# Overflow expert jobs: issuing the down-projection weight loads from the GpSimd queue instead of the sync queue

A Trainium2 kernel in raw Bass, reviewed for correctness before it was run.

## The reference

~~~python
import jax, jax.numpy as jnp
from jax import lax
import numpy as np
D_MODEL = 1024
BATCH = 1
SEQ = 256
DEPTH = 2
EPS = 1e-6
HEAD_DIM = 64
ROPE_THETA = 10000.0
BLOCK = 128
SWA_HEADS = 8
SWA_KV_HEADS = 2
SWA_WINDOW = BLOCK
DSA_HEADS = 8
DSA_KV_HEADS = 2
IDX_HEADS = 4
IDX_DIM = 64
DSA_TOPK = 256
RET_HEADS = 4
RET_KEY_DIM = 64
RET_VAL_DIM = 128
RET_CHUNK = 128
POOL_WINDOWS = (2, 4, 8, 16)
POOL_GROUP_DIM = 128
N_BRANCH = 4
BRANCH_WIDTH = 512
MEM_LEN = 256
X_HEADS = 4
X_HEAD_DIM = D_MODEL // X_HEADS
D_FF = (7 * D_MODEL) // 2
N_EXPERTS = 8
TOP_K = 2
IN_SIZES = (
    SWA_HEADS * HEAD_DIM, SWA_KV_HEADS * HEAD_DIM, SWA_KV_HEADS * HEAD_DIM,
    DSA_HEADS * HEAD_DIM, DSA_KV_HEADS * HEAD_DIM, DSA_KV_HEADS * HEAD_DIM,
    IDX_HEADS * IDX_DIM, IDX_DIM, IDX_HEADS,
    RET_HEADS * RET_KEY_DIM, RET_HEADS * RET_KEY_DIM, RET_HEADS * RET_VAL_DIM, RET_HEADS * RET_VAL_DIM,
    len(POOL_WINDOWS) * POOL_GROUP_DIM,
    N_BRANCH * D_MODEL,
)
D_IN = sum(IN_SIZES)
kernel_name = "hybrid_gated_parallel_mixer_block"
def rms_norm(x, g):
    xf = x.astype(jnp.float32)
    y = xf * lax.rsqrt(jnp.mean(xf * xf, axis=-1, keepdims=True) + EPS)
    return (y * g.astype(jnp.float32)).astype(x.dtype)
def rope_tables(positions):
    inv = 1.0 / (ROPE_THETA ** (jnp.arange(0, HEAD_DIM, 2, dtype=jnp.float32) / HEAD_DIM))
    ang = positions.astype(jnp.float32)[..., None] * inv
    return jnp.cos(ang)[:, :, None, :], jnp.sin(ang)[:, :, None, :]
def apply_rope(x, cos, sin):
    x1, x2 = jnp.split(x.astype(jnp.float32), 2, axis=-1)
    return jnp.concatenate([x1 * cos - x2 * sin, x2 * cos + x1 * sin], axis=-1).astype(x.dtype)
def sliding_window_attention(q, k, v, sink):
    B, T, Hq, Dh = q.shape
    Hkv = k.shape[2]
    G = Hq // Hkv
    nb = T // BLOCK
    qb = q.reshape(B, nb, BLOCK, Hkv, G, Dh)
    kb = k.reshape(B, nb, BLOCK, Hkv, Dh)
    vb = v.reshape(B, nb, BLOCK, Hkv, Dh)
    prev = lambda z: jnp.concatenate([jnp.zeros_like(z[:, :1]), z[:, :-1]], axis=1)
    kw = jnp.concatenate([prev(kb), kb], axis=2)
    vw = jnp.concatenate([prev(vb), vb], axis=2)
    s = jnp.einsum("bnqhgd,bnkhd->bnhgqk", qb, kw).astype(jnp.float32) * (Dh ** -0.5)
    qi = jnp.arange(BLOCK)[:, None] + BLOCK
    ki = jnp.arange(2 * BLOCK)[None, :]
    rel = qi - ki
    band = (rel >= 0) & (rel < SWA_WINDOW)
    blk = jnp.arange(nb)[:, None, None]
    mask = band[None] & ((blk > 0) | (ki >= BLOCK)[None])
    s = jnp.where(mask[None, :, None, None], s, -jnp.inf)
    sk = sink.astype(jnp.float32).reshape(Hkv, G)[None, None, :, :, None, None]
    m = jnp.maximum(jnp.max(s, axis=-1, keepdims=True), sk)
    p = jnp.exp(s - m)
    p = p / (jnp.sum(p, axis=-1, keepdims=True) + jnp.exp(sk - m))
    o = jnp.einsum("bnhgqk,bnkhd->bnqhgd", p.astype(v.dtype), vw)
    return o.reshape(B, T, Hq * Dh)
def dsa_attention(q, k, v, q_idx, k_idx, w_idx):
    B, T, Hq, Dh = q.shape
    Hkv = k.shape[2]
    G = Hq // Hkv
    nb = T // BLOCK
    n_sel = min(DSA_TOPK, T // 4)
    to_blocks = lambda z: jnp.moveaxis(z.reshape(B, nb, BLOCK, *z.shape[2:]), 1, 0)
    gather = jax.vmap(lambda table, idx: table[idx])
    key_pos = jnp.arange(T)
    def one_block(args):
        q_b, qi_b, wi_b, start = args
        t = start + jnp.arange(BLOCK)
        logits = jnp.einsum("bqhd,bsd->bqhs", qi_b, k_idx).astype(jnp.float32) * (IDX_DIM ** -0.5)
        score = jnp.einsum("bqhs,bqh->bqs", jax.nn.relu(logits), wi_b.astype(jnp.float32))
        causal = key_pos[None, :] <= t[:, None]
        score = jnp.where(causal[None], score, -jnp.inf)
        _, idx = lax.top_k(score, n_sel)
        valid = idx <= t[None, :, None]
        k_sel = gather(k, idx)
        v_sel = gather(v, idx)
        qg = q_b.reshape(B, BLOCK, Hkv, G, Dh)
        s = jnp.einsum("bqhgd,bqkhd->bqhgk", qg, k_sel).astype(jnp.float32) * (Dh ** -0.5)
        s = jnp.where(valid[:, :, None, None, :], s, -jnp.inf)
        p = jax.nn.softmax(s, axis=-1)
        o = jnp.einsum("bqhgk,bqkhd->bqhgd", p.astype(v.dtype), v_sel)
        return o.reshape(B, BLOCK, Hq * Dh)
    starts = jnp.arange(nb, dtype=jnp.int32) * BLOCK
    out = lax.map(one_block, (to_blocks(q), to_blocks(q_idx), to_blocks(w_idx), starts))
    return jnp.moveaxis(out, 0, 1).reshape(B, T, Hq * Dh)
def retention(q, k, v, g):
    B, T, H, Dk = q.shape
    Dv = v.shape[-1]
    C = RET_CHUNK
    nc = T // C
    f32 = jnp.float32
    log_gamma = jnp.log1p(-(2.0 ** (-5.0 - jnp.arange(H, dtype=f32))))
    pos = jnp.arange(C, dtype=f32)
    rel = pos[:, None] - pos[None, :]
    decay = jnp.where(rel >= 0, jnp.exp(log_gamma[:, None, None] * jnp.maximum(rel, 0.0)), 0.0)
    q_decay = jnp.exp(log_gamma[:, None] * (pos + 1.0))[None, :, :, None]
    k_decay = jnp.exp(log_gamma[:, None] * (C - 1.0 - pos))[None, :, :, None]
    chunk_decay = jnp.exp(log_gamma * C)[None, :, None, None]
    to_chunks = lambda z: z.astype(f32).reshape(B, nc, C, H, z.shape[-1]).transpose(1, 0, 3, 2, 4)
    qc, kc, vc = to_chunks(q), to_chunks(k * (Dk ** -0.5)), to_chunks(v)
    def step(state, inp):
        qb, kb, vb = inp
        inner = jnp.einsum("bhnm,bhmv->bhnv", jnp.einsum("bhnd,bhmd->bhnm", qb, kb) * decay, vb)
        cross = jnp.einsum("bhnd,bhdv->bhnv", qb, state) * q_decay
        state = state * chunk_decay + jnp.einsum("bhmd,bhmv->bhdv", kb * k_decay, vb)
        return state, inner + cross
    state0 = jnp.zeros((B, H, Dk, Dv), f32)
    _, out = lax.scan(step, state0, (qc, kc, vc))
    out = out.transpose(1, 0, 3, 2, 4).reshape(B, T, H, Dv)
    out = out * lax.rsqrt(jnp.mean(out * out, axis=-1, keepdims=True) + EPS)
    return (jax.nn.silu(g.astype(f32)) * out.reshape(B, T, H * Dv)).astype(v.dtype)
def multiscale_pool(u, pool_w, pool_scale):
    B, T, _ = u.shape
    G = len(POOL_WINDOWS)
    uf = u.astype(jnp.float32).reshape(B, T, G, POOL_GROUP_DIM)
    csum = jnp.cumsum(uf, axis=1)
    t = jnp.arange(T)
    pooled = []
    for gi, w in enumerate(POOL_WINDOWS):
        c = csum[:, :, gi]
        lag = jnp.pad(c, ((0, 0), (w, 0), (0, 0)))[:, :T]
        cnt = jnp.minimum(t + 1, w).astype(jnp.float32)[None, :, None]
        pooled.append((c - lag) / cnt)
    pooled = jnp.stack(pooled, axis=2)
    y = jnp.einsum("btgc,gcd->btgd", pooled - uf, pool_w.astype(jnp.float32))
    return (y.reshape(B, T, G * POOL_GROUP_DIM) * pool_scale.astype(jnp.float32)).astype(u.dtype)
def token_mixer(h, cos, sin, w_in, sink, w_branch, w_out, pool_w, pool_scale):
    B, T, _ = h.shape
    proj = h @ w_in
    splits = np.cumsum(IN_SIZES)[:-1].tolist()
    (a_q, a_k, a_v, b_q, b_k, b_v, i_q, i_k, i_w,
     r_q, r_k, r_v, r_g, p_u, gates) = jnp.split(proj, splits, axis=-1)
    heads = lambda z, n: z.reshape(B, T, n, -1)
    rope = lambda z: apply_rope(z, cos, sin)
    o_a = sliding_window_attention(rope(heads(a_q, SWA_HEADS)), rope(heads(a_k, SWA_KV_HEADS)),
                                   heads(a_v, SWA_KV_HEADS), sink)
    o_b = dsa_attention(rope(heads(b_q, DSA_HEADS)), rope(heads(b_k, DSA_KV_HEADS)),
                        heads(b_v, DSA_KV_HEADS), rope(heads(i_q, IDX_HEADS)),
                        rope(i_k[:, :, None, :])[:, :, 0], i_w * (IDX_HEADS ** -0.5))
    o_c = retention(rope(heads(r_q, RET_HEADS)), rope(heads(r_k, RET_HEADS)),
                    heads(r_v, RET_HEADS), r_g)
    o_d = multiscale_pool(p_u, pool_w, pool_scale)
    branches = jnp.stack([o_a, o_b, o_c, o_d], axis=2)
    up = jnp.einsum("btnc,ncd->btnd", branches, w_branch)
    gate = jax.nn.sigmoid(gates.reshape(B, T, N_BRANCH, D_MODEL).astype(jnp.float32)).astype(h.dtype)
    merged = jnp.sum(gate * up, axis=2)
    return merged @ w_out
def memory_cross_attention(h, m, w_xq, w_xkv, w_xo):
    B, T, _ = h.shape
    M = m.shape[1]
    q = (h @ w_xq).reshape(B, T, X_HEADS, X_HEAD_DIM)
    k, v = jnp.split(m @ w_xkv, 2, axis=-1)
    k = k.reshape(B, M, X_HEADS, X_HEAD_DIM)
    v = v.reshape(B, M, X_HEADS, X_HEAD_DIM)
    s = jnp.einsum("bthd,bmhd->bhtm", q, k).astype(jnp.float32) * (X_HEAD_DIM ** -0.5)
    p = jax.nn.softmax(s, axis=-1)
    o = jnp.einsum("bhtm,bmhd->bthd", p.astype(v.dtype), v).reshape(B, T, X_HEADS * X_HEAD_DIM)
    return o @ w_xo
def swiglu(h, w_gu, w_down):
    g, u = jnp.split(h @ w_gu, 2, axis=-1)
    return (jax.nn.silu(g) * u) @ w_down
def moe_ffn(h, router_w, w_gu, w_down):
    logits = (h @ router_w).astype(jnp.float32)
    top_val, top_idx = lax.top_k(logits, TOP_K)
    top_w = jax.nn.softmax(top_val, axis=-1)
    gate = jnp.sum(jax.nn.one_hot(top_idx, N_EXPERTS, dtype=jnp.float32) * top_w[..., None], axis=-2)
    gate = gate.astype(h.dtype)
    out = jnp.zeros_like(h)
    for e in range(N_EXPERTS):
        out = out + gate[..., e:e + 1] * swiglu(h, w_gu[e], w_down[e])
    return out
def setup_inputs(seed: int = 0) -> dict:
    key = jax.random.key(seed)
    ks = jax.random.split(key, 24)
    f32 = jnp.float32
    n_dense = (DEPTH + 1) // 2
    n_moe = DEPTH // 2
    n_pool = len(POOL_WINDOWS)
    xw = X_HEADS * X_HEAD_DIM
    def dense(k, shape, fan_in):
        return jax.random.normal(k, shape, f32) * (fan_in ** -0.5)
    def gain(k, shape, scale=0.02):
        return 1.0 + scale * jax.random.normal(k, shape, f32)
    return {
        "x": jax.random.normal(ks[0], (BATCH, SEQ, D_MODEL), f32),
        "mem": jax.random.normal(ks[1], (BATCH, MEM_LEN, D_MODEL), f32),
        "positions": jnp.arange(SEQ, dtype=jnp.int32)[None, :]
        + jax.random.randint(ks[2], (BATCH, 1), 0, 1024, dtype=jnp.int32),
        "norm_mix": gain(ks[3], (DEPTH, D_MODEL)),
        "w_in": dense(ks[4], (DEPTH, D_MODEL, D_IN), D_MODEL),
        "attn_sink": 0.5 * jax.random.normal(ks[5], (DEPTH, SWA_HEADS), f32),
        "w_branch": dense(ks[6], (DEPTH, N_BRANCH, BRANCH_WIDTH, D_MODEL), BRANCH_WIDTH),
        "w_out": dense(ks[7], (DEPTH, D_MODEL, D_MODEL), D_MODEL),
        "pool_w": dense(ks[8], (DEPTH, n_pool, POOL_GROUP_DIM, POOL_GROUP_DIM), POOL_GROUP_DIM),
        "pool_scale": gain(ks[9], (DEPTH, n_pool * POOL_GROUP_DIM), 0.1),
        "norm_cross": gain(ks[10], (DEPTH, D_MODEL)),
        "norm_mem": gain(ks[11], (DEPTH, D_MODEL)),
        "w_xq": dense(ks[12], (DEPTH, D_MODEL, xw), D_MODEL),
        "w_xkv": dense(ks[13], (DEPTH, D_MODEL, 2 * xw), D_MODEL),
        "w_xo": dense(ks[14], (DEPTH, xw, D_MODEL), xw),
        "norm_ffn": gain(ks[15], (DEPTH, D_MODEL)),
        "dense_w_gu": dense(ks[16], (n_dense, D_MODEL, 2 * D_FF), D_MODEL),
        "dense_w_down": dense(ks[17], (n_dense, D_FF, D_MODEL), D_FF),
        "router_w": dense(ks[18], (n_moe, D_MODEL, N_EXPERTS), D_MODEL),
        "moe_w_gu": dense(ks[19], (n_moe, N_EXPERTS, D_MODEL, 2 * D_FF), D_MODEL),
        "moe_w_down": dense(ks[20], (n_moe, N_EXPERTS, D_FF, D_MODEL), D_FF),
        "norm_final": gain(ks[21], (D_MODEL,)),
    }
def reference(x, mem, positions, norm_mix, w_in, attn_sink, w_branch, w_out, pool_w, pool_scale,
              norm_cross, norm_mem, w_xq, w_xkv, w_xo, norm_ffn, dense_w_gu, dense_w_down,
              router_w, moe_w_gu, moe_w_down, norm_final):
    cos, sin = rope_tables(positions)
    for layer in range(DEPTH):
        h = rms_norm(x, norm_mix[layer])
        x = x + token_mixer(h, cos, sin, w_in[layer], attn_sink[layer], w_branch[layer],
                            w_out[layer], pool_w[layer], pool_scale[layer])
        h = rms_norm(x, norm_cross[layer])
        m = rms_norm(mem, norm_mem[layer])
        x = x + memory_cross_attention(h, m, w_xq[layer], w_xkv[layer], w_xo[layer])
        h = rms_norm(x, norm_ffn[layer])
        if layer % 2 == 0:
            x = x + swiglu(h, dense_w_gu[layer // 2], dense_w_down[layer // 2])
        else:
            x = x + moe_ffn(h, router_w[layer // 2], moe_w_gu[layer // 2], moe_w_down[layer // 2])
    return rms_norm(x, norm_final)
_drawn_inputs = setup_inputs
def setup_inputs(seed=0):
    import zlib
    import numpy as np
    out = dict(_drawn_inputs(seed))
    spreads = {}
    factors = {'attn_sink': 4.372, 'norm_cross': 2.667, 'norm_final': 2.747}
    for name, (base, spread) in spreads.items():
        noise = np.random.default_rng([zlib.crc32(name.encode()), seed]).standard_normal(out[name].shape)
        drawn = base * np.exp(spread * noise) if base else spread * noise
        out[name] = __import__('jax').numpy.asarray(drawn.astype(out[name].dtype))
    for name, factor in factors.items():
        out[name] = (out[name] * factor).astype(out[name].dtype)
    return out
~~~

## The kernel before

This version passed the check below.

Parts that the change does not touch are left out, as marked.

~~~python
import math
from contextlib import ExitStack
import numpy as np
import concourse.bass as bass
from concourse import mybir
F32 = mybir.dt.float32
F32R = mybir.dt.float32r
I32 = mybir.dt.int32
U32 = mybir.dt.uint32
ALU = mybir.AluOpType
ACT = mybir.ActivationFunctionType
AX = mybir.AxisListType
P = 128
EPS = 1e-6
ROPE_THETA = 10000.0
HEAD_DIM = 64
N_SEL = 64
NEG = -1.0e30
TAKEN = -3.0e38
TWO_PI = 2.0 * math.pi
PI2_A = 6.28125
PI2_B = 4059 / 2.0 ** 21
PI2_C = TWO_PI - PI2_A - PI2_B
TRIG_SINES = 4
TRIG_DECAY = 8
TRIG_REDUCED = 19
ROUTE_FIRST = 3
ROUTE_MEMBER = 10
ROUTE_COUNTED = 15
NO_SLOT = 1000.0
CAP = 96
GROUP = 32
GROUPS_X = CAP // GROUP
STRIPS = P // GROUP
ROUTE_IDS = 6
LIGHT = 4
JOB_ORDER = (0, 4, 1, 5, 2, 6, 3, 7)
SCATTER_AT = (1, 3)
FIRST_KEY = 8192.0
TURNED = [f"x{w}{n}" for w in "kq" for n in range(4)]
SLOTS = 6
CYCLE = 6
LEAD = 5
RING = 32768
UNIT = 512
XUNITS = 2
XW = [2048, 1536]
ROWS = 4
UP_TAIL = 3
# ... lines 50 to 80 left out
class Signal:
    def __init__(self, sem, steps):
        self.sem, self.steps = sem, list(steps)
    def at(self, turn, step):
        return turn * len(self.steps) + (self.steps.index(step) + 1)
GROUPS = ["a0", "a1", "b0", "b1"]
def plan_job():
# ... lines 88 to 125 left out
def build(nc, x_in, mem_in, positions, norm_mix, w_in, attn_sink, w_branch, w_out, pool_w, pool_scale,
          norm_cross, norm_mem, w_xq, w_xkv, w_xo, norm_ffn, dense_w_gu, dense_w_down, router_w,
          moe_w_gu, moe_w_down, norm_final, out):
    DEPTH, D = norm_mix.shape
    T = x_in.shape[1]
    NT = T // P
    KD = D // P
    E, F = moe_w_down.shape[1], moe_w_down.shape[2]
    UNITS = F // UNIT
    JOBS_MAX = E + ROUTE_IDS
    assert NT == 2 and KD == 8 and UNITS == 7 and E == 8 and DEPTH == 2
    CHUNKS, ORDER = plan_chunks()
    CH = {c.name: c for c in CHUNKS}
    DENSE = plan_dense(UNITS)
    JOB = plan_job()
    OFFSETS, FREED_BY = plan_ring(JOB, E)
    SPARE_OFFSETS, SPARE_FREED_BY = plan_spare(JOB)
    UNIT_BLOCKS = 6
    MIX_BLOCKS = len(ORDER)
    FFN_BLOCKS = UNITS * UNIT_BLOCKS
    LAYER_BLOCKS = MIX_BLOCKS + FFN_BLOCKS
    assert len(DENSE) == FFN_BLOCKS and sum(XW) == F and max(XW) <= 4 * UNIT
    assert RING >= (2 * SLOTS * 4 + 16) * UNIT
    assert MIX_BLOCKS % CYCLE == 0 and FFN_BLOCKS % CYCLE == 0 and CYCLE == SLOTS
    SMALL = [small_uses(layer) for layer in range(DEPTH)]
    small_bank = [{name: i % 4 for i, name in enumerate(uses)} for uses in SMALL]
    ctx = ExitStack()
    with ctx:
        def sb(name, shape, dt=F32):
            return ctx.enter_context(nc.sbuf_tensor(name, shape, dt))
        def sb_shared(name, shape, low_name, low_shape):
            with nc.sbuf_tensor(name, shape, F32) as plain:
                pass
            return plain, sb(low_name, low_shape, F32R)
        def sem(name):
            return ctx.enter_context(nc.semaphore(name))
# ... lines 162 to 164 left out
        with nc.sbuf_tensor("ring", [P, RING], F32) as ring:
# ... lines 166 to 220 left out
        def view(area, lo, *shape):
            n = int(np.prod(shape))
            names = "abcd"[:len(shape)]
            pat = f"p ({' '.join(names)}) -> p {' '.join(names)}"
            return area[:, lo:lo + n].rearrange(pat, **dict(zip(names, shape)))
# ... lines 226 to 273 left out
        slot_now = sb("slot_now", [P, 2, NT, 2])
        route_i = sb("route_i", [P, E + ROUTE_IDS + 1], I32)
        N_MORE = E + ROUTE_IDS
        gain_rows = area_b[0:16, 1024:1024 + P]
# ... lines 278 to 285 left out
        bank = [ctx.enter_context(nc.psum_tensor(f"bank{i}", [P, 512], F32)) for i in range(8)]
# ... lines 287 to 312 left out
        block_used = sem("block_used")
        expert_landed = [sem(f"expert_landed{i}") for i in range(len(JOB))]
        expert_used = sem("expert_used")
        up_halved = sem("up_halved")
        small_full = Signal(sem("small_full"), [f"{l} {s}" for l in range(DEPTH) for s in SMALL[l]])
# ... lines 318 to 346 left out
        ROPE_CHUNKS = ["idx", "bq", "kv", "aq", "rqk"]
# ... lines 348 to 409 left out
        def expert_buffer(j, o):
            at = OFFSETS[j][o] if isinstance(j, int) and j < E else SPARE_OFFSETS[o]
            return ring[:, at:at + block_floats(JOB[o])]
        def expert_in(j):
            return (j + 1) * 16
        def before_experts(lo, hi):
# ... lines 416 to 422 left out
            return max(needs)
        def expert_done(j, o):
            return j * len(JOB) + o + 1
        def rows_of(strip):
            return slice(strip * GROUP, (strip + 1) * GROUP)
        G0, U0, D0, D1 = 0, 8, 16, 20
        PICKS_AT = D0 + 1
        def turned_view(buffer, b):
# ... lines 431 to 439 left out
        PLANNED = ([(0, c, i) for c, i in ORDER] + [("dense", step, None) for step in DENSE]
                   + [(1, c, i) for c, i in ORDER])
        EXPERTS_BASE = (LAYER_6 + MIX_6, 0)
        def chunk_source(name, i, layer):
# ... lines 444 to 454 left out
            if name.startswith("gate"):
                branch, half = "ABCD".index(name[4]), int(name[5])
                return w1(w_in, 3908 + branch * 1024 + half * 512, 512)
            if name.startswith("up"):
                branch, half = "ABCD".index(name[2]), int(name[3])
                return w_branch[layer, branch, :, half * 512:(half + 1) * 512].rearrange("(k p) n -> p k n", p=P)
            if name in TURNED:
                lo = int(name[-1]) * 256
                return {"k": w_xkv, "q": w_xq}[name[1]][layer, :, lo:lo + 256].rearrange("(k p) n -> p k n", p=P)
            lo = int(name[-1]) * 512
            return w1({"out": w_out, "xkv": w_xkv, "xo": w_xo}[name[:-1]], lo, 512)
        def gu_source(w, e, unit, which, i):
            col = unit * UNIT + which * F
            return w[bass.ds(e, 1), i * 512:(i + 1) * 512, bass.ds(col, UNIT)].rearrange(
                "a (k p) n -> p (a k) n", p=P)
        def down_source(w, e, unit, half):
            return w[bass.ds(e, 1), bass.ds(unit * UNIT, UNIT), half * 512:(half + 1) * 512].rearrange(
                "a (k p) n -> p (a k) n", p=P)
        def expert_source(e, o):
            which, at = JOB[o]
            if which == "d":
                rows = P * ROWS
                return moe_w_down[0, bass.ds(e, 1), at * rows:(at + 1) * rows, :].rearrange("a (p k) n -> p (a k) n", k=ROWS)
            col = "gu".index(which) * F
            return moe_w_gu[0, bass.ds(e, 1), at * P:(at + 1) * P, col:col + F].rearrange("a p n -> p (a n)")
        block = ctx.enter_context(nc.Block())
        def bank_sem(layer, name):
# ... lines 482 to 509 left out
        def normed_at(layer, g):
            return layer * len(GROUPS) + GROUPS.index(g) + 1
        @block.sync
        def _(sp):
# ... lines 514 to 518 left out
            def load_expert(e, o, j):
                buffer = expert_buffer(j, o)
                if not isinstance(j, int):
                    if SPARE_FREED_BY[o] is None:
                        sp.wait_ge(expert_used, expert_done(j - 1, len(JOB) - 1))
                    else:
                        sp.wait_ge(expert_used, expert_done(j, SPARE_FREED_BY[o]))
                elif FREED_BY[j][o] is None:
                    sp.wait_ge(block_used, before_experts(OFFSETS[j][o], OFFSETS[j][o] + block_floats(JOB[o])))
                else:
                    sp.wait_ge(expert_used, expert_done(*FREED_BY[j][o]))
                if JOB[o][0] == "d":
                    sp.dma_start(buffer.rearrange("p (k n) -> p k n", n=D), expert_source(e, o)).then_inc(expert_landed[o], 16)
                else:
                    sp.dma_start(buffer, expert_source(e, o)).then_inc(expert_landed[o], 16)
            def load_planned(n):
# ... lines 535 to 541 left out
                elif c.name[:3] in ("upA", "upB"):
                    branch, half = "ABCD".index(c.name[2]), int(c.name[3])
                    rows = w_branch[layer, branch, :, half * 512:(half + 1) * 512].rearrange("(g m d) n -> g d m n", g=2, d=64)
                    sp.wait_ge(block_used, number((0, n)) + 1)
                    sp.dma_start(raw[0:64, n % SLOTS, :, :], rows[0]).then_inc(raw_landed[n % SLOTS], 16)
                    sp.dma_start(raw[64:128, n % SLOTS, :, :], rows[1]).then_inc(up_landed[half], 16)
                elif c.name == "kv":
                    load_block((0, n), chunk_source("kv", i, layer), 256)
                    sp.dma_start(raw[:, n % SLOTS, :, 256:512], chunk_source("kv second", i, layer)).then_inc(kv_landed[i], 16)
                elif c.name in TURNED:
                    sp.wait_ge(block_used, number((0, n)) + 1)
                    sp.dma_start(turned_view(raw, (0, n)), chunk_source(c.name, i, layer)).then_inc(raw_landed[n % SLOTS], 16)
                else:
                    load_block((0, n), chunk_source(c.name, i, layer), c.n)
            start(gain_rows[:, :], norm_mix.rearrange("l (k p) -> (l k) p", p=P), gains_landed)
            first_block = chunk_source("pu", 0, 0)
            def load_x(part, first, last):
                start(x[:, :, first:last], x_in[0, :, first:last].rearrange("(t p) d -> p t d", p=P), x_landed[part])
            load_x(0, 0, 256)
            start(raw[:, 0, 0:2, :], first_block[:, 0:2, :], first_landed)
            load_x(1, 256, 512)
            start(raw[:, 0, 2:4, :], first_block[:, 2:4, :], raw_landed[0])
            load_x(2, 512, 1024)
            load_planned(1)
            load_planned(2)
            load_planned(3)
            load_planned(4)
            start(tok[:, :, :], mem_in[0].rearrange("(t p) d -> p t d", p=P), mem_landed)
            start(pw[:, :, :], pool_w[0].rearrange("g c d -> c g d"), pool_w_landed)
            load_planned(5)
            start(rw[:, :, :], router_w[0].rearrange("(k p) e -> p k e", p=P))
            start(sink_sb[:, :, :], attn_sink.rearrange("(a l) h -> a l h", a=1).broadcast_to([P, DEPTH, 8]))
            for n in range(6, LAYER_BLOCKS):
                load_planned(n)
            start(pw[:, :, :], pool_w[1].rearrange("g c d -> c g d"), pool_w_landed)
            for n in range(LAYER_BLOCKS, LAYER_BLOCKS + MIX_BLOCKS):
                load_planned(n)
            opening = [o for o in range(len(JOB)) if FREED_BY[0][o] is None]
            opening.sort(key=lambda o: before_experts(OFFSETS[0][o], OFFSETS[0][o] + block_floats(JOB[o])))
            for o in opening + list(range(len(opening), D0)):
                load_expert(0, o, 0)
            sp.wait_ge(routed, 1)
            for j in range(1, E):
                rank = JOB_ORDER[j]
                e = sp.value_load(route_i[0:1, rank:rank + 1], min_val=0, max_val=E - 1)
                for o in range(D0):
                    load_expert(e, o, j)
            n_more = sp.value_load(route_i[0:1, N_MORE:N_MORE + 1], min_val=0, max_val=ROUTE_IDS)
            with sp.If(n_more > 0):
                with sp.Fori(0, n_more) as k:
                    e = sp.value_load(route_i[0:1, bass.ds(k + E, 1)], min_val=0, max_val=E - 1)
                    for o in range(len(JOB)):
                        load_expert(e, o, k + E)
            sp.wait_ge(x_scaled, n_more + (E - 1))
            sp.nop()
            sp.dma_start(final_gain, norm_final.rearrange("(a d) -> a d", a=1).broadcast_to([P, D])).then_inc(final_landed, 16)
            for half in range(2):
                cols = slice(half * 512, (half + 1) * 512)
                sp.wait_ge(final_rows, 1 + half)
                sp.dma_start(out[0, 0:P, cols], tok[:, 0, cols]).then_inc(stored, 16)
            sp.wait_ge(last_rows, 1)
            sp.dma_start(out[0, P:T, 0:512], tok[:, 1, 0:512]).then_inc(stored, 16)
            sp.wait_ge(stored, 16 * 4)
        @block.gpsimd
        def _(gp):
            made = [0]
            def step(ins):
                made[0] += 1
                ins.then_inc(const_step, 1)
            def settle():
                gp.wait_ge(const_step, made[0])
            step(gp.memset(ident[:, :], 0.0))
            step(gp.memset(eps_sb[:, :], EPS))
            settle()
            step(gp.affine_select(out=ident[:, :], in_=ident[:, :], compare_op=ALU.not_equal, fill=1.0, base=0,
                                  pattern=[[-1, P]], channel_multiplier=1))
            settle()
            gp.sem_inc(consts_ready, 1)
            for j in range(32):
                inv = np.float32(1.0) / np.float32(ROPE_THETA) ** (np.float32(2 * j) / np.float32(HEAD_DIM))
                step(gp.memset(inv_freq[:, j:j + 1], float(inv)))
            step(gp.iota(sel_mask[:, 0:T].bitcast(I32), pattern=[[1, T]], base=0, channel_multiplier=-1))
            settle()
            gp.sem_inc(consts_ready, 1)
            for g in range(4):
                w = 2 ** (g + 1)
                step(gp.memset(pool_m0[:, g, :], 1.0 / w))
                step(gp.memset(pool_m1[:, g, :], 1.0 / w))
            settle()
            for g in range(4):
                for t in range(2 ** (g + 1) - 1):
                    step(gp.memset(pool_m0[:, g, t:t + 1], 1.0 / (t + 1)))
            settle()
            for g in range(4):
                for m, n in ((pool_m0, 144), (pool_m1, P)):
                    step(gp.affine_select(out=m[:, g, :], in_=m[:, g, :], compare_op=ALU.is_ge, fill=0.0, base=0,
                                          pattern=[[1, n]], channel_multiplier=-1))
            settle()
            for g in range(4):
                for m, n in ((pool_m0, 144), (pool_m1, P)):
                    step(gp.affine_select(out=m[:, g, :], in_=m[:, g, :], compare_op=ALU.is_ge, fill=0.0,
                                          base=2 ** (g + 1) - 1, pattern=[[-1, n]], channel_multiplier=1))
# ... lines 644 to 651 left out
            settle()
            gp.affine_select(out=mask_a[:, :], in_=mask_c[:, :], compare_op=ALU.is_ge, fill=NEG, base=-1,
                             pattern=[[1, T]], channel_multiplier=-1).then_inc(consts_ready, 1)
            def shape_decay():
                gp.wait_ge(trig_step, TRIG_DECAY)
                for h in range(4):
                    step(gp.affine_select(out=decay[:, h, :], in_=decay[:, h, :], compare_op=ALU.is_ge, fill=0.0, base=0,
                                          pattern=[[1, T]], channel_multiplier=-1))
                settle()
                gp.tensor_scalar(decay[:, :, :], decay[:, :, :], 0.125, None, ALU.mult).then_inc(consts_ready, 1)
            def added(layer, name, t, out, a, b):
                gp.tensor_tensor(out, a, b, ALU.add).then_inc(rope_add.sem, 1)
            for layer in range(DEPTH):
                for n, name in enumerate(ROPE_CHUNKS):
                    for t in range(NT):
                        gp.wait_ge(rope_mult.sem, rope_mult.at(layer, f"{name}{t}"))
                        if n:
                            gp.wait_ge(small_full.sem, full_at(layer, f"tr_{ROPE_CHUNKS[n - 1]}{t}"))
                        a, b, o = rope1[:, t, :], rope2[:, t, :], roped[:, t, :]
                        if name == "idx":
                            gp.tensor_tensor(o[:, 0:320], a[:, 0:320], b[:, 0:320], ALU.add)
                            added(layer, name, t, o[:, 320:384], a[:, 256:320], b[:, 256:320])
                        elif name == "kv":
                            added(layer, name, t, o[:, 0:256], a[:, 0:256], b[:, 0:256])
                        elif name in ("bq", "aq"):
                            v = lambda y: y.rearrange("p (g m d) -> p g m d", g=2, m=4)
                            added(layer, name, t, o.rearrange("p (m g d) -> p g m d", g=2, m=4), v(a), v(b))
                        else:
                            added(layer, name, t, o, a, b)
                    if layer == 0 and name == "aq":
                        shape_decay()
            gp.wait_ge(bank_sem(DEPTH - 1, "pool1"), emptied_at(DEPTH - 1, "pool1"))
            step(gp.memset(ones, 1.0))
            step(gp.iota(slots_iota.bitcast(I32), pattern=[[1, P]], base=0, channel_multiplier=0))
            settle()
            step(gp.tensor_copy(slots_iota, slots_iota.bitcast(I32)))
            for j in range(JOBS_MAX + 1):
                step(gp.memset(job_row[:, j:j + 1], float(JOB_ORDER[j] if j < E else j)))
            gp.affine_select(out=triu, in_=ones, compare_op=ALU.is_gt, fill=0.0, base=0,
                             pattern=[[1, P]], channel_multiplier=-1).then_inc(consts_ready, 1)
            gp.wait_ge(tables_ready, 1)
            for n in range(2):
                step(gp.iota(pair_slots[:, n * P:(n + 1) * P].bitcast(I32), pattern=[[0, 2], [1, 2 * GROUP]] if n == 0 else [[0, STRIPS], [1, GROUP]],
                             base=n * 2 * GROUP, channel_multiplier=0))
            settle()
            gp.tensor_copy(pair_slots, pair_slots.bitcast(I32)).then_inc(consts_ready, 1)
            def slots_of_job(j):
                gp.tensor_copy(slot_now[:, :, :, :], job_slots[:, :, :, bass.ds(j, 2)]).then_inc(slots_chosen, 1)
            def load_down(e, j):
                for o in range(D0, len(JOB)):
                    gp.wait_ge(expert_used, expert_done(*FREED_BY[j][o]))
                    gp.dma_start(expert_buffer(j, o).rearrange("p (k n) -> p k n", n=D), expert_source(e, o)).then_inc(expert_landed[o], 16)
            slots_of_job(0)
            load_down(0, 0)
            gp.wait_ge(routed, 1)
            for j in range(1, E):
                gp.wait_ge(picks_made, j)
                slots_of_job(j)
                rank = JOB_ORDER[j]
                load_down(gp.value_load(route_i[0:1, rank:rank + 1], min_val=0, max_val=E - 1), j)
            n_jobs = gp.value_load(route_i[0:1, N_MORE:N_MORE + 1], min_val=0, max_val=ROUTE_IDS) + E
            with gp.Fori(E, n_jobs) as j:
                gp.wait_ge(picks_made, j)
                slots_of_job(j)
        @block.scalar
        def _(act):
            def hi(b, width=UNIT):
                act.wait_ge(raw_landed[slot(b)], landed_at(b))
                act.wait_ge(block_used, number(b) + 1)
                act.activation(w_hi[:, slot(b), :, 0:width], raw[:, slot(b), :, 0:width], ACT.Copy).then_inc(hi_done, 1)
            def hi_planned(n):
                if n >= len(PLANNED):
                    return
                layer, c, i = PLANNED[n]
                if layer == "dense":
                    hi((0, n))
                    return
                if c.name == "kv":
                    act.wait_ge(kv_landed[i], (layer + 1) * 16)
                if c.name[:3] in ("upA", "upB"):
                    act.wait_ge(up_landed[int(c.name[3])], (2 * layer + "AB".index(c.name[2]) + 1) * 16)
                hi((0, n), c.n)
            def square_sum(src, junk, own, turn, step):
                act.activation(junk[:, 0, :], src[:, 0, :], ACT.Square, accum_out=ss[:, 0:1]).then_inc(own.sem, 1)
                act.wait_ge(own.sem, own.at(turn, step))
            def root_of_mean(own, other, turn, step):
                act.wait_ge(other.sem, other.at(turn, step))
                act.activation(rt[:, :], ss[:, :], ACT.Sqrt, bias=eps_sb[:, 0:1], scale=1.0 / D).then_inc(own.sem, 1)
            def norm_scale(layer, name, junk):
                square_sum(x, junk, norm_act, layer, f"{name} sq")
                root_of_mean(norm_act, norm_dve, layer, f"{name} sq")
            def split_gain(layer, name, dst, kind, q):
                act.wait_ge(small_full.sem, full_at(layer, name))
                for i, k in enumerate((2 * q, 2 * q + 1)):
                    ins = act.activation(dst[:, 0, k, :], small(layer, name)[:, i * T:(i + 1) * T], ACT.Copy,
                                         scale=gain_at(layer, kind, k))
                ins.then_inc(act_hi.sem, 1)
            def split_pool(layer, i):
                act.wait_ge(small_full.sem, full_at(layer, f"pooly{i}"))
                for j in range(2):
                    g = 2 * i + j
                    ins = act.activation(stat1[:, 0, g, :], small(layer, f"pooly{i}")[:, j * T:(j + 1) * T], ACT.Copy,
                                         scale=gains[:, 64 + 4 * layer + g:65 + 4 * layer + g])
                ins.then_inc(act_hi.sem, 1)
            def split_rows(layer, name, dst, t):
                act.wait_ge(small_full.sem, full_at(layer, name))
                act.activation(dst[:, :, t * P:(t + 1) * P],
                                         small(layer, name)[:, :].rearrange("p (k n) -> p k n", k=4), ACT.Copy).then_inc(act_hi.sem, 1)
            def split_branch(layer, letter, k0, user):
                act.wait_ge(bank_sem(layer, f"o_{letter.lower()}1"), emptied_at(layer, f"o_{letter.lower()}1"))
                act.wait_ge(block_used, chunk_at(layer, user))
                for t in range(NT):
                    act.activation(stat1[:, 0, k0:k0 + 4, t * P:(t + 1) * P], branch_of(letter, t), ACT.Copy).then_inc(act_hi.sem, 1)
            def split_pair(layer, name, dst, q):
                act.wait_ge(small_full.sem, full_at(layer, name))
# ... lines 767 to 781 left out
            def exps(layer, g):
                t, sig = int(g[1]), soft_dve[g]
                nk = P * (t + 1)
                act.wait_ge(sig.sem, sig.at(layer, "shift"))
# ... lines 786 to 797 left out
            def probs_copied(layer, g):
                t = int(g[1])
                for i in range(2 * (t + 1)):
                    copy_small(layer, f"p_{g}_{i}", probs_t[:, 4 * i:4 * i + 4, :], 4)
            head_tiles = {"idx": (10, 13, 1), "bq": (0, 4, 1), "kv": (4, 10, 5), "aq": (5, 9, 1), "rqk": (13, 17, 1)}
            def heads_copied(layer, name):
                lo, hi_, by = head_tiles[name]
                for t in range(NT):
                    n = len(range(lo, hi_, by))
                    copy_small(layer, f"tr_{name}{t}", heads_t[:, lo:hi_:by, t * P:(t + 1) * P], n)
            def gates_out(layer, name, before):
                if before is not None:
                    if before[0] == "D":
                        act.wait_ge(acc_free[1].sem, acc_free[1].at(layer, f"up{before}"))
# ... lines 812 to 837 left out
            def turned_high(layer, name):
                c, n = CH[name], int(name[-1])
                act.wait_ge(acc_free[c.parity].sem, acc_free[c.parity].at(layer, name))
                high = (kT_hi if name[1] == "k" else qT_hi)[:, 2 * n:2 * n + 2, :]
# ... lines 842 to 871 left out
            def work(layer, name, i):
# ... lines 873 to 918 left out
                elif at == ("gateD1", 1):
                    gates_out(layer, "gateD1", "D0")
                elif at == ("upD1", 0):
                    act.wait_ge(small_full.sem, full_at(layer, "o_a0"))
# ... lines 923 to 1035 left out
            def expert_silu(j, first):
                act.wait_ge(expert_used, expert_done(j, U0 - 1))
                if not first:
                    act.wait_ge(ffn_hid.sem, ffn_hid.at(j - 1, "1"))
# ... lines 1040 to 1049 left out
            def expert_job(j, first, last=False):
# ... lines 1051 to 1058 left out
                act.activation(turned_pick, pick_bank[:, :].rearrange("p (b t) -> p b t", b=2), ACT.Copy).then_inc(pick_copied, 1)
                act.wait_ge(expert_used, expert_done(j, len(JOB) - 1))
                act.activation(y_sb[:, 0, :], down_banks[0][:, :], ACT.Copy).then_inc(y_copied_act, 1)
            def first_block_hi(kt):
# ... lines 1063 to 1112 left out
            act.wait_ge(routed, 1)
            n_jobs = act.value_load(route_i[0:1, N_MORE:N_MORE + 1], min_val=0, max_val=ROUTE_IDS) + E
            with act.Fori(1, n_jobs - 1) as j:
                expert_job(j, False)
# ... lines 1117 to 1132 left out
        def _(dve):
# ... lines 1134 to 1137 left out
            def lo_planned(n):
                if n >= len(PLANNED):
                    return
                layer, c, i = PLANNED[n]
# ... lines 1142 to 1284 left out
            def soft_start(layer, g):
                t, sig = int(g[1]), soft_dve[g]
                nk, banks = P * (t + 1), 2 * (t + 1)
                if g == "a0":
                    dve.wait_ge(rope_add.sem, rope_add.at(layer, "rqk1"))
                else:
                    before = GROUPS[GROUPS.index(g) - 1]
                    dve.wait_ge(small_full.sem, full_at(layer, f"p_{before}_{2 * (int(before[1]) + 1) - 1}"))
                if g[0] == "a":
                    mask = mask_a[:, :] if t else mask_c[:, P:T]
# ... lines 1295 to 1320 left out
            def soft_end(layer, g):
# ... lines 1322 to 1329 left out
                dve.wait_ge(sig.sem, sig.at(layer, "inv"))
                nk = P * (int(g[1]) + 1)
                dve.tensor_tensor(scores[:, :, 0:nk], scores[:, :, 0:nk],
                                  sinv[:, :].rearrange("p (h a) -> p h a", a=1).broadcast_to([P, 8, nk]),
                                  ALU.mult).then_inc(soft_normed, 1)
            def soft_out(layer, g):
                name = f"o_{g}"
                dve.wait_ge(small_full.sem, full_at(layer, name))
                if g[0] == "b":
                    dve.wait_ge(small_full.sem, full_at(layer, "tC1"))
                dve.tensor_copy(o_buf[:, 1 if g[0] == "a" else 0, int(g[1]), :], small(layer, name)[:, :]).then_inc(bank_sem(layer, name), 1)
            def retention_decayed(layer):
                if layer == 0:
# ... lines 1343 to 1360 left out
            def gated(layer, name, between=None):
                branch, half, c = name[2], int(name[3]), CH[name]
                cols = slice(half * 512, (half + 1) * 512)
                dve.wait_ge(acc_free[CH[f"gate{branch}{half}"].parity].sem, acc_free[CH[f"gate{branch}{half}"].parity].at(layer, f"gate{branch}{half}"))
# ... lines 1365 to 1368 left out
                ins.then_inc(acc_free[c.parity].sem, 1)
                if between is not None:
                    between()
                dve.wait_ge(acc_free[c.parity].sem, acc_free[c.parity].at(layer, name))
                if branch != "D":
                    dve.tensor_tensor(merged[:, :, cols], merged[:, :, cols], gate[:, :, :], ALU.add).then_inc(up_added.sem, 1)
            def residual(layer, name):
                c, half = CH[name], int(name[-1])
                if (layer, name) != (DEPTH - 1, "xo1"):
                    dve.wait_ge(block_used, chunk_at(layer, name))
# ... lines 1379 to 1414 left out
            def turned_sum(layer, name):
                c, n = CH[name], int(name[-1])
                dve.wait_ge(block_used, chunk_at(layer, name))
                for j in range(2):
# ... lines 1419 to 1421 left out
            def turned_low(layer, name):
                n = int(name[-1])
                high, low = (kT_hi, kT_lo) if name[1] == "k" else (qT_hi, qT_lo)
                dve.wait_ge(turned_hi.sem, turned_hi.at(layer, name))
# ... lines 1426 to 1626 left out
            def expert_hidden(j, v, first):
# ... lines 1628 to 1632 left out
                else:
                    dve.wait_ge(expert_used, expert_done(j, D0 - 1))
                    dve.wait_ge(ffn_tr.sem, ffn_tr.at(j, "0"))
                for g in range(GROUPS_X):
# ... lines 1637 to 1659 left out
            def picks(j):
                dve.wait_ge(slots_chosen, j + 1)
                if isinstance(j, int):
                    dve.wait_ge(consts_ready, 6)
                for t in range(NT):
# ... lines 1665 to 1674 left out
            def expert_job(j, first, last=False):
# ... lines 1676 to 1682 left out
                if not last:
                    gathered(j + 1)
                dve.wait_ge(expert_used, expert_done(j, len(JOB) - 1))
                dve.tensor_copy(y_sb[:, 1, :], down_banks[1][:, :]).then_inc(y_copied_dve, 1)
            def last_scattered(t, half):
# ... lines 1688 to 1767 left out
            def route_second():
# ... lines 1769 to 1773 left out
                step(dve.tensor_copy(ids[:, N_MORE:N_MORE + 1], incl[:, 7:8]))
                dve.tensor_copy(route_i[:, :], ids).then_inc(routed, 1)
            def route_places(t):
                if t == 0:
# ... lines 1778 to 1859 left out
            dve.wait_ge(routed, 1)
            n_jobs = dve.value_load(route_i[0:1, N_MORE:N_MORE + 1], min_val=0, max_val=ROUTE_IDS) + E
            with dve.Fori(1, n_jobs - 1) as j:
                expert_job(j, False)
# ... lines 1864 to 1881 left out
        def _(pe):
# ... lines 1883 to 1888 left out
            def consume(b, stationary, k0, dsts, n, first, last, low=in_place_lo, between=None, signal_rows=False):
# ... lines 1890 to 1892 left out
                for t, dst in enumerate(dsts):
                    if t and between is not None:
                        between()
                    for kt in range(4):
# ... lines 1897 to 1927 left out
            def scores_of(layer, g):
                t, q0, kt_ = int(g[1]), (5 if g[0] == "a" else 0), (4 if g[0] == "a" else 9)
                nk, banks = P * (t + 1), 2 * (t + 1)
                hn = 8 // banks
# ... lines 1932 to 1941 left out
            def probs_of(layer, g):
                t = int(g[1])
                pe.wait_ge(soft_normed, normed_at(layer, g))
                for i in range(2 * (t + 1)):
# ... lines 1946 to 1948 left out
            def outs_of(layer, g):
                t, which = int(g[1]), (0 if g[0] == "a" else 1)
                b = opened(layer, f"o_{g}")
                for i in range(max(0, 2 * (t + 1) - 4), 2 * (t + 1)):
# ... lines 1953 to 2282 left out
            def up_products(j, o, g, v):
                which, k = JOB[o]
                dst = (gate_banks if which == "g" else up_banks)[g][v]
                w = expert_buffer(j, o).rearrange("p (b q c) -> p q b c", q=STRIPS, c=GROUP * ROWS)
# ... lines 2287 to 2290 left out
            def up_block(j, o, groups, first):
                for g in range(groups):
# ... lines 2293 to 2300 left out
                    for v in range(XUNITS):
                        ins = up_products(j, o, g, v)
                ins.then_inc(expert_used, 1)
            def up_blocks_by_half(j, groups):
                for v in range(XUNITS):
                    for o in range(D0 - UP_TAIL, D0):
                        if v == 0:
                            pe.wait_ge(expert_landed[o], expert_in(j))
                        for g in range(groups):
                            ins = up_products(j, o, g, v)
                        if v:
                            ins.then_inc(expert_used, 1)
                        elif o == D0 - 1:
                            ins.then_inc(up_halved, 1)
            def down_products(j, o, groups):
                v, m0 = (0, (o - D0) * ROWS) if o < D1 else (1, (o - D1) * ROWS)
                hidden, w = (hidden0_t, hidden1_t)[v], expert_buffer(j, o)
                opens, ends = o == D0, o == len(JOB) - 1
                for n in range(ROWS):
                    for h in range(2):
# ... lines 2321 to 2326 left out
                    for a in range(2):
                        for h in range(2):
                            at = (n - 1 + a) * D + h * 512
                            ins = pe.matmul(down_banks[1][rows_of(2 * h + a), :], hidden[:, 2, m0 + n - 1 + a, :], w[:, at:at + 512],
                                            start=(opens and n == 1), stop=(ends and n == ROWS - 1))
                ins.then_inc(expert_used, 1)
            def expert_ready(j, o, first):
                if o == G0 and not first:
# ... lines 2335 to 2341 left out
                elif o == U0:
                    pe.wait_ge(scatter_added, j * (2 * NT))
                elif o == D0:
                    pe.wait_ge(ffn_tr.sem, ffn_tr.at(j, "0"))
                    if not first:
# ... lines 2347 to 2357 left out
            def rows_of_next(j, groups):
                if isinstance(j, int) and j == 0:
                    pe.wait_ge(tokens_act, 2)
                pe.wait_ge(picks_made, j + 1)
# ... lines 2362 to 2389 left out
            def expert_job(j, first, groups=GROUPS_X, groups_before=GROUPS_X, groups_next=GROUPS_X):
                for o in range(len(JOB)):
                    if o == D0 - UP_TAIL:
                        up_blocks_by_half(j, groups)
                    if D0 - UP_TAIL <= o < D0:
                        continue
                    expert_ready(j, o, first)
                    if o < D0:
                        up_block(j, o, groups, first)
                    else:
# ... lines 2400 to 2439 left out
            pe.wait_ge(routed, 1)
            n_more = pe.value_load(route_i[0:1, N_MORE:N_MORE + 1], min_val=0, max_val=ROUTE_IDS)
            expert_job(E - 1, False, groups_of[E - 1], groups_of[E - 2], GROUPS_X)
            with pe.If(n_more < 1):
# ... lines 2444 to 2448 left out
_INS = ["x", "mem", "positions", "norm_mix", "w_in", "attn_sink", "w_branch", "w_out", "pool_w", "pool_scale",
        "norm_cross", "norm_mem", "w_xq", "w_xkv", "w_xo", "norm_ffn", "dense_w_gu", "dense_w_down", "router_w",
        "moe_w_gu", "moe_w_down", "norm_final"]
def kernel(**inputs):
# ... lines 2453 to 2458 left out
    for name in _INS:
        a = _np.ascontiguousarray(inputs[name])
        arrays[f"in_{name}"] = a
        args.append(nc.dram_tensor(f"in_{name}", a.shape, _mybir.dt.from_np(a.dtype), kind="ExternalInput").ap())
    args.append(nc.dram_tensor("out_0", inputs["x"].shape, _mybir.dt.float32, kind="ExternalOutput").ap())
# ... lines 2464 to 2467 left out
~~~

## The change

The eight regular expert jobs already split their weight traffic: sync loads the gate and up blocks, and GpSimd loads the down blocks. The change gives the run-time loop of overflow jobs the same split. `sp` stops at `range(D0)`, and `load_down` learns the spare ring plan so that the `gp` loop can load the remaining blocks. Each down block then waits only for its own space and no longer queues behind the gate and up loads on the sync sequencer.

~~~diff
--- before.py
+++ after.py
@@ -589,9 +589,9 @@
             n_more = sp.value_load(route_i[0:1, N_MORE:N_MORE + 1], min_val=0, max_val=ROUTE_IDS)
             with sp.If(n_more > 0):
                 with sp.Fori(0, n_more) as k:
                     e = sp.value_load(route_i[0:1, bass.ds(k + E, 1)], min_val=0, max_val=E - 1)
-                    for o in range(len(JOB)):
+                    for o in range(D0):
                         load_expert(e, o, k + E)
             sp.wait_ge(x_scaled, n_more + (E - 1))
             sp.nop()
             sp.dma_start(final_gain, norm_final.rearrange("(a d) -> a d", a=1).broadcast_to([P, D])).then_inc(final_landed, 16)
@@ -698,9 +698,14 @@
             def slots_of_job(j):
                 gp.tensor_copy(slot_now[:, :, :, :], job_slots[:, :, :, bass.ds(j, 2)]).then_inc(slots_chosen, 1)
             def load_down(e, j):
                 for o in range(D0, len(JOB)):
-                    gp.wait_ge(expert_used, expert_done(*FREED_BY[j][o]))
+                    if isinstance(j, int):
+                        gp.wait_ge(expert_used, expert_done(*FREED_BY[j][o]))
+                    elif SPARE_FREED_BY[o] is None:
+                        gp.wait_ge(expert_used, expert_done(j - 1, len(JOB) - 1))
+                    else:
+                        gp.wait_ge(expert_used, expert_done(j, SPARE_FREED_BY[o]))
                     gp.dma_start(expert_buffer(j, o).rearrange("p (k n) -> p k n", n=D), expert_source(e, o)).then_inc(expert_landed[o], 16)
             slots_of_job(0)
             load_down(0, 0)
             gp.wait_ge(routed, 1)
@@ -712,8 +717,9 @@
             n_jobs = gp.value_load(route_i[0:1, N_MORE:N_MORE + 1], min_val=0, max_val=ROUTE_IDS) + E
             with gp.Fori(E, n_jobs) as j:
                 gp.wait_ge(picks_made, j)
                 slots_of_job(j)
+                load_down(gp.value_load(route_i[0:1, bass.ds(j, 1)], min_val=0, max_val=E - 1), j)
         @block.scalar
         def _(act):
             def hi(b, width=UNIT):
                 act.wait_ge(raw_landed[slot(b)], landed_at(b))
~~~

## The check

The check is the build for the chip, then a run in the instruction-level simulator with its race detector on. The run must end, and the outputs must be finite and agree with the reference within bounds. The ways it can end:

A. it passes
B. a data race: two accesses to the same memory (SBUF, PSUM or DRAM) that nothing orders, a PSUM bank conflict among them
C. a semaphore race: a wait that different increments can meet, or an increment or clear that is not ordered with a wait and can change what the wait sees
D. deadlock or hang: instructions wait on each other for ever, whether the build finds the cycle, the simulator stops, or the run times out
E. NaN or inf turns up in an output or on the way
F. wrong values: finite, but they differ from the reference by more than the check allows
G. a read of memory that was never written or still holds another tile's data, or an access out of bounds
H. the build refuses the kernel: no space, an operand or instruction that the hardware rules do not allow, or a check of the builder such as low-precision accumulation
I. the chip stops the program with an error

## The review, before the run

**Coverage of blocks.** `JOB` has 8 gate, 8 up and 7 down blocks (F = 3584 and 512 rows per down block), so D0 = 16 and `len(JOB)` = 23. Sync now issues 0..15 and `load_down` issues 16..22, so each block is loaded once per overflow job. Sync iterates `k` in 0..n_more-1 and uses `k + E`. GpSimd iterates `j` in E..n_jobs-1. The trips match, and both read `route_i` at the same column, at most 13 of 15. `gp.wait_ge(routed, 1)` still precedes the read.

**`expert_landed[o]`, o >= 16.** PE waits for `expert_in(j)`, which is (j+1)*16. GpSimd adds 16 per job in jobs 0..7 and now 16 per overflow job. Job 8 reaches 144, as required. The next increment of the same semaphore is issued only after an `expert_used` wait that implies the previous job's block was consumed. Two loads therefore never share a semaphore in flight.

**Ring reuse.** The new branches repeat the waits of `load_expert`: `expert_done(j - 1, len(JOB) - 1)` for None, otherwise `expert_done(j, SPARE_FREED_BY[o])`. `expert_used` is monotone, and PE increments it after waiting for landing. The wait therefore covers both the old DMA write and the old matmul reads.

Sync order used to put block 16 behind block 15, and that order is gone. It was not the protection, because overlap is guarded by the freed-by block. A gate block of the next job that reuses a down block's space is marked None and waits for all 23 blocks of the previous job. `expert_buffer` takes `SPARE_OFFSETS` for a non-integer `j`, as before.

**Deadlock through GpSimd order.** This is the riskiest part. GpSimd reaches `slots_of_job(j+1)` only after `load_down(e, j)` has passed every wait, and DVE's `picks` waits on `slots_chosen`. `plan_spare` is not shown, so its numbers must be estimated.

- A gate or up block is 3584 floats, a down block is 4096 and the ring is 32768.
- Packed in sequence from 0, blocks 0..8 fill 32256 floats and 9..15 occupy 0..25088.
- Block 16 then sits at 25088 and is freed by block 8. Blocks 17..22 wrap and are freed by 10, 11, 12, 13, 14 and 15.
- With eight slots of 4096, block 22 is freed by 14.

Either way no wait names a down block, so GpSimd passes `load_down` once PE finishes the up blocks. Those need sync's loads, the previous job's DVE and ScalarE work and this job's `expert_silu` on ScalarE. They do not need `slots_of_job(j+1)`. `up_blocks_by_half` releases 13, 14 and 15 before the first down block. `slots_of_job(j)` precedes `load_down(j)`, so `picks(j)` is not held by it. The integer jobs run this same chain and passed.

**`slot_now`.** It is rewritten only after `gp.wait_ge(picks_made, j)`, which is unchanged.

**End of the sync program.** Sync no longer waits for late up blocks of the last overflow job before `sp.wait_ge(x_scaled, n_more + (E - 1))`. The `final_gain` DMA may be issued earlier. With n_more = 0 sync already arrives there without any down-block wait, so the x_scaled wait has to be the real guard. The location of `final_gain` is not shown.

**Zero trips.** Sync guards its loop with `sp.If(n_more > 0)`, while `gp.Fori(E, n_jobs)` has no guard. If `Fori` ran its body once on an empty range, job 8 would wait on `expert_used` for ever. Formerly the extra trip would have been harmless. An empty range is the natural reading of `Fori`, and this loop was already unguarded.

**Operands and numerics.** The DMA shape, the dynamic expert slice and the rearrange are those of the regular GpSimd loads. There is no cast, and each partition reads 16 KiB contiguously. Register-valued waits and `bass.ds(j, …)` are already used on this engine. The bytes and the matmul order are unchanged. A DVE 2-port operation can delay software descriptor generation (the Trainium skill, "SBUF — State Buffer"), which costs time only.

Least trusted: the longer `gp.Fori` body, both its empty-range behaviour and the unseen `SPARE_FREED_BY` values.

A 88%, B 3%, C 1%, D 5%, E 0.5%, F 1%, G 0.5%, H 1%, I 0%

Forecast: A

## The result

The version deadlocked.

~~~text
DeadlockException: Deadlock detected!
simulate(): machine quiescent with 5 timeline(s) still parked — deadlock:
  core 0 I-15612: parked on SemWait { wait: SyncWait { sync_type: semaphore, id: 97, ant_name: Some("barrier_Pool_Activation_PE_DVE_SP_release"), wait_mode: sem_ge_imm, wait_value: Some(1), wait_reg: None }, receive_overhead_ns: 4 }
  core 0 I-15614: parked on SemWait { wait: SyncWait { sync_type: semaphore, id: 97, ant_name: Some("barrier_Pool_Activation_PE_DVE_SP_release"), wait_mode: sem_ge_imm, wait_value: Some(1), wait_reg: None }, receive_overhead_ns: 12 }
  core 0 I-15616: parked on SemWait { wait: SyncWait { sync_type: semaphore, id: 97, ant_name: Some("barrier_Pool_Activation_PE_DVE_SP_release"), wait_mode: sem_ge_imm, wait_value: Some(1), wait_reg: None }, receive_overhead_ns: 11 }
  core 0 I-15618: parked on SemWait { wait: SyncWait { sync_type: semaphore, id: 97, ant_name: Some("barrier_Pool_Activation_PE_DVE_SP_release"), wait_mode: sem_ge_imm, wait_value: Some(1), wait_reg: None }, receive_overhead_ns: 0 }
  core 0 I-15823: parked on SemWait { wait: SyncWait { sync_type: semaphore, id: 150, ant_name: Some("expert_used"), wait_mode: sem_ge_reg, wait_value: None, wait_reg: Some("Pool_tmp_1963") }, receive_overhead_ns: 8 }
  The program has branches, so an instruction said to be still to come may never run.
  Core 0: PL is stuck at I-15823 (FusedRegOps, just before kernel.py:708): expert_used (Sem150) is 184 and must be >= 193. PE I-14973 (Matmult, kernel.py:2294) would have added 1, but PE has gone past it and it hasn't run.
  Core 0: PE is stuck at I-15614 (EventSemaphore, just after kernel.py:2384): barrier_Pool_Activation_PE_DVE_SP_release (Sem97) is 0 and must be >= 1. PL I-15621 (EventSemaphore) would add 4, but comes 25 instructions after I-15823, where PL is stuck.
  Core 0: DVE is stuck at I-15616 (EventSemaphore, just after kernel.py:1885): barrier_Pool_Activation_PE_DVE_SP_release (Sem97) is 0 and must be >= 1. PL I-15621 (EventSemaphore) would add 4, but comes 25 instructions after I-15823, where PL is stuck.
  Core 0: ACT is stuck at I-15612 (EventSemaphore, just after kernel.py:1137): barrier_Pool_Activation_PE_DVE_SP_release (Sem97) is 0 and must be >= 1. PL I-15621 (EventSemaphore) would add 4, but comes 25 instructions after I-15823, where PL is stuck.
  Core 0: SP is stuck at I-15618 (EventSemaphore, just after kernel.py:603): barrier_Pool_Activation_PE_DVE_SP_release (Sem97) is 0 and must be >= 1. PL I-15621 (EventSemaphore) would add 4, but comes 25 instructions after I-15823, where PL is stuck.
~~~

## The repair

A later version passed the same check. Against the failing version:

~~~diff
--- before.py
+++ after.py
@@ -709,22 +709,23 @@
             slots_of_job(0)
             load_down(0, 0)
             gp.wait_ge(routed, 1)
             for j in range(1, E):
                 gp.wait_ge(picks_made, j)
                 slots_of_job(j)
                 rank = JOB_ORDER[j]
                 load_down(gp.value_load(route_i[0:1, rank:rank + 1], min_val=0, max_val=E - 1), j)
             n_jobs = gp.value_load(route_i[0:1, N_MORE:N_MORE + 1], min_val=0, max_val=ROUTE_IDS) + E
-            with gp.Fori(E, n_jobs) as j:
-                gp.wait_ge(picks_made, j)
-                slots_of_job(j)
-                load_down(gp.value_load(route_i[0:1, bass.ds(j, 1)], min_val=0, max_val=E - 1), j)
+            with gp.If(n_jobs > E):
+                with gp.Fori(E, n_jobs) as j:
+                    gp.wait_ge(picks_made, j)
+                    slots_of_job(j)
+                    load_down(gp.value_load(route_i[0:1, bass.ds(j, 1)], min_val=0, max_val=E - 1), j)
         @block.scalar
         def _(act):
             def hi(b, width=UNIT):
                 act.wait_ge(raw_landed[slot(b)], landed_at(b))
                 act.wait_ge(block_used, number(b) + 1)
                 act.activation(w_hi[:, slot(b), :, 0:width], raw[:, slot(b), :, 0:width], ACT.Copy).then_inc(hi_done, 1)
             def hi_planned(n):
                 if n >= len(PLANNED):
                     return
~~~

## Why

**The fault.** The GpSimd loop `with gp.Fori(E, n_jobs) as j:` executes its body once even when the range is empty. The change put waits into that body that only a real overflow job can satisfy.

**What the numbers say.** PE adds to `expert_used` once per block. `JOB` has 8 gate, 8 up and 7 down blocks, so one job adds 23 and the eight regular jobs add 8 × 23 = 184. The tool reports `expert_used (Sem150) is 184`. PE is already at the final barrier, so it will run no further job. Hence no overflow job existed: `n_more` was 0, and `n_jobs` was 0 + E = 8. `Fori(8, 8)` should have had no trip.

GpSimd is nevertheless inside `load_down`, waiting on a register value of 193. `expert_done(j, o)` is `j * len(JOB) + o + 1`, and 8 × 23 + 8 + 1 = 193. This is block 8 of job 8, a job that does not exist. The message places the wait just before line 708, which in the changed file is the `gp.dma_start` of `load_down`. The line above it is `gp.wait_ge(expert_used, expert_done(j, SPARE_FREED_BY[o]))`. So some down block has `SPARE_FREED_BY[o]` equal to 8. The review's packing estimate gives that for block 16, the first one.

**Order of events.**
1. GpSimd finishes the regular jobs and enters the loop body with `j` = 8.
2. `gp.wait_ge(picks_made, j)` is met, since the stuck instruction lies after it. `slots_of_job(j)` follows.
3. `load_down` waits for 193.
4. PE had I-14973 before its final barrier I-15614 in code order, but its branch skipped it: "PE has gone past it and it hasn't run".
5. PE, DVE, ScalarE and sync wait at the barrier. GpSimd's I-15621 would release them, and it comes 25 instructions after I-15823.

So this is not a cycle between two working engines. One engine waits for an increment that is never made, and the other four wait for that engine.

**Why the earlier version passed.** The old body contained only the `picks_made` wait and `slots_of_job(j)`. An extra trip would have copied slots for a job that never ran, and ended. The sync loop, which did contain `expert_used` waits, stood under `with sp.If(n_more > 0):`. Moving the down loads out of the guarded loop into the unguarded one removed that protection.

**The repair.** The line `with gp.If(n_jobs > E):` skips the loop when no overflow job exists. The other changed lines are the same body, indented. This is a cure: the wait for job 8 is issued only when job 8 will run on PE. The sync loop's `range(D0)` and the new branches of `load_down` stay as they were, so neither had to change for the check to pass.

**Not settled.** How `Fori` is lowered is not shown. That its body runs once on an empty range follows from the stuck position, the value 184 and the passing repair. The failing run had no overflow job. No run shown is known to have one, so the new loads inside a real overflow job count as not run.

## On a chip

With inputs that give no overflow job, a chip would very likely hang as well: the emitted program makes GpSimd wait for 193 on a semaphore that stops at 184. The Trainium skill, "Debugging Trainium Hangs", names unsatisfiable semaphore waits as a cause of kernel hangs. This rests on the code, the tool message and that page; not run on a chip.

## The review in hindsight

The review named the exact mechanism under "Zero trips": "If `Fori` ran its body once on an empty range, job 8 would wait on `expert_used` for ever." It then dismissed it with "An empty range is the natural reading of `Fori`, and this loop was already unguarded", gave D 5% and forecast A.

Neither half of that step settles the question. The printed sync code has `with sp.If(n_more > 0):` directly around `with sp.Fori(0, n_more) as k:`. If an empty `Fori` made no trip, that guard would hold back no load. The loops in ScalarE and DVE run from 1 to `n_jobs - 1`, at least 7, so they are never empty and tell nothing.

The passing of the unguarded GpSimd loop was no evidence either. The review itself had said that the extra trip "would have been harmless" there. The sentence "The trips match" compared only the bounds and left out the guard.

Its packing estimate held up as far as the run reaches: block 16 freed by block 8 yields the 193 of the message.

## What to carry to other kernels

When waits or loads move from one run-time loop to another, compare the guards around the two loops as well as their bounds, and work the zero-trip case through. An `If` that looks redundant around a loop suggests that the loop may run its body once on an empty range. An unguarded loop that has passed proves nothing about empty ranges if its old body did no harm on a stray trip.
